# A change to a kernel

A Trainium2 kernel in raw Bass. Each change is traced through the code before it is run; then its result is given, and at the end why.

## The inputs

From the reference program:

~~~python
D_MODEL = 1024
BATCH = 1
SEQ = 256
DEPTH = 2
GRID_W = 64
CTX_LEN = 256
EPS = 1e-6
F32 = jnp.float32
SSD_HEADS = 8
SSD_HEAD_DIM = 64
SSD_INNER = SSD_HEADS * SSD_HEAD_DIM
SSD_GROUPS = 2
SSD_STATE = 128
SSD_CHUNK = 128
SSD_CONV = 3
SSD_GN = SSD_GROUPS * SSD_STATE
SSD_XB = SSD_INNER + SSD_GN
SSD_CONV_DIM = SSD_XB + SSD_GN
ATTN_HEADS = 8
ATTN_KV_HEADS = 2
ATTN_HEAD_DIM = 64
ATTN_Q_PER_KV = ATTN_HEADS // ATTN_KV_HEADS
ATTN_INNER = ATTN_HEADS * ATTN_HEAD_DIM
ATTN_KV_INNER = ATTN_KV_HEADS * ATTN_HEAD_DIM
ATTN_BLOCK = 128
ATTN_SCALE = ATTN_HEAD_DIM ** -0.5
ROPE_THETA = 10000.0
ROPE_AXIS_DIM = ATTN_HEAD_DIM // 2
HY_WIDTH = 512
HY_CONV = 3
HY_BANDS = 16
HY_EMB = 1 + 2 * HY_BANDS
HY_HIDDEN = 64
HY_FAST_DECAY_PCT = 0.3
HY_SLOW_DECAY_PCT = 1.5
HY_TARGET = 1e-2
D_MIX = SSD_INNER + ATTN_INNER + HY_WIDTH
D_FF = ((8 * D_MODEL // 3 + 255) // 256) * 256
N_MOD = 6
OFF_K = 0
OFF_V = OFF_K + ATTN_KV_INNER
OFF_XB = OFF_V + ATTN_KV_INNER
~~~

The reference program's inputs, by name, type and shape:

~~~text
x: float32 [1, 256, 1024]
c: float32 [1, 1024]
ctx: float32 [1, 256, 1024]
c_ctx: float32 [1024]
w_mod: float32 [2, 1024, 6144]
b_mod: float32 [2, 6144]
norm1_g: float32 [2, 1024]
w_in: float32 [2, 1024, 3856]
ssd_conv_w: float32 [2, 3, 1024]
ssd_conv_b: float32 [2, 1024]
ssd_a_log: float32 [2, 2, 8]
ssd_dt_bias: float32 [2, 2, 8]
ssd_d: float32 [2, 8]
ssd_norm_g: float32 [2, 512]
q_norm_g: float32 [2, 64]
k_norm_g: float32 [2, 64]
attn_norm_g: float32 [2, 512]
hy_conv_w: float32 [2, 3, 1536]
hy_conv_b: float32 [2, 1536]
hy_w1: float32 [2, 33, 64]
hy_b1: float32 [2, 64]
hy_freq: float32 [2, 64]
hy_w2: float32 [2, 64, 64]
hy_b2: float32 [2, 64]
hy_w3: float32 [2, 64, 1024]
hy_bias: float32 [2, 512]
hy_norm_g: float32 [2, 512]
w_out: float32 [2, 1536, 1024]
norm2_g: float32 [2, 1024]
w_gu: float32 [2, 1024, 5632]
w_down: float32 [2, 2816, 1024]
final_g: float32 [1024]
~~~

## The kernel

This version passes the check below. Parts that the changes do not touch are left out, as marked.

~~~python
import numpy as np
import concourse.bass as bass
from concourse import mybir
from contextlib import ExitStack
F32 = mybir.dt.float32
F32R = mybir.dt.float32r
ACT = mybir.ActivationFunctionType
ALU = mybir.AluOpType
AX_X = mybir.AxisListType.X
P = 128
D = 1024
L = 256
T = 2 * L
DEPTH = 2
KD = D // P
EPS = 1e-6
HEADS, HD = 8, 64
QKW = (HEADS + 2) * HD
GN = 256
NFREQ = 4
DFF = 2816
MODB = 6 * KD
CW = 256
OFF_K, OFF_XB, OFF_DT, OFF_C, OFF_Q, OFF_Z, OFF_HY = 0, 256, 1024, 1040, 1296, 1808, 2320
V_BMOD, V_N1, V_N2, V_SSDG, V_ATTG, V_HYG, V_SCB, V_HCB, V_FIN = 0, 48, 56, 64, 68, 72, 76, 84, 96
NA = 104
V_SCW, V_HCW, V_C, V_CC = NA, NA + 24, NA + 60, NA + 68
NB = 76
NV = NA + NB
W_IN = ([("xbc", OFF_XB + CW * i, i) for i in range(3)] + [("xbc", OFF_C, 3)]
# ... lines 31 to 33 left out
FFN = [(0, 6), (6, 5)]
STAGES = [("in", 15, 15), ("out", 8, 4), ("gu0", 12, 12), ("down0", 8, 4), ("gu1", 10, 10), ("down1", 8, 4)]
def plan():
    at, g, q = {}, 0, 0
    for l in range(DEPTH):
        for name, chunks, pairs in STAGES:
            at[l, name] = (g, q)
            g, q = g + chunks, q + pairs
    return at
PLAN = plan()
LAST_CHUNK = PLAN[DEPTH - 1, "down1"][0] + 7
HALF = 4 * CW
SMALL_LOADS = 18
CONV_CHUNKS = sum(kind in ("xbc", "hy") for kind, _, _ in W_IN)
CONV_BANK = (5, 6, 7, 0)
MODS = DEPTH * MODB // 2
MODS_BEFORE, MODS_IN, MODS_SSD, MODS_ATT = 9, 11, 8, 8
PV_BEFORE = (0, 8 * T // P)
def ffn_at(l, part):
    return l * sum(n for _, n in FFN) + sum(n for _, n in FFN[:part])
def constants():
# ... lines 55 to 80 left out
    row, col = np.repeat(np.arange(L // 64), 64).astype(f4), np.tile(np.arange(64), L // 64).astype(f4)
# ... lines 82 to 86 left out
def backbone(nc, x, c, ctx_in, c_ctx, w_mod, b_mod, norm1_g, w_in, ssd_conv_w, ssd_conv_b, ssd_a_log,
# ... lines 88 to 90 left out
    with ExitStack() as stack:
        base = (nc.sbuf_base + 63) // 64 * 64
        KB = 1024
        def at(name, kb, shape, dt=F32):
            return nc.alloc_sbuf_tensor_at(name, [P] + shape, dt, offset=base + int(kb * KB))
        def sem(name):
            return stack.enter_context(nc.semaphore(name))
        xT = at("xT", 0, [KD, T])
# ... lines 99 to 109 left out
        c_sq = at("c_sq", 184, [6, P])
        c_fwd = at("c_fwd", 187, [2, 6 * P])
        c_inv = at("c_inv", 193, [NFREQ, L])
        c_rope = at("c_rope", 197, [2, 2, HD])
        vecT = at("vecT", 198, [DEPTH, NV])
        modv = at("modv", 199.5, [DEPTH, MODB, 2])
        amod = at("amod", 200.25, [DEPTH, 2, KD, 2])
        qkg = at("qkg", 200.5, [DEPTH, 2, HD])
# ... lines 118 to 120 left out
        bc16 = at("bc16", 203, [DEPTH, 3, 16])
        cact = at("cact", 203.5, [KD, 2])
        hyc = at("hyc", 203.625, [4])
        (dtr, dab, dmx, dt, adt, cs, ncs, tot, wst, ecs, etot) = (
            at(n, 203.75 + 0.25 * i, [4, 16]) for i, n in enumerate(
                ("dtr", "dab", "dmx", "dt", "adt", "cs", "ncs", "tot", "wst", "ecs", "etot")))
# ... lines 127 to 130 left out
        t_w3, t_decay, t_hyb = at("t_w3", 168, [D]), at("t_decay", 172, [2, 512]), at("t_hyb", 176, [512])
        t_w1, t_w2, t_feats = at("t_w1", 182, [HD]), at("t_w2", 182.25, [HD]), at("t_feats", 182.5, [L])
        t_arg, t_k, t_h = at("t_arg", 64, [L]), at("t_k", 65, [L]), at("t_h", 66, [2, L])
        t_filt = at("t_filt", 68, [2, D])
        t_mod = at("t_mod", 84, [4, 512])
        t_sum, t_diff = at("t_sum", 76, [2, 512]), at("t_diff", 80, [2, 512])
# ... lines 137 to 140 left out
        stag = at("stag", 32, [DEPTH, 2, P])
# ... lines 142 to 153 left out
        em = at("em", 40, [4, T])
# ... lines 155 to 165 left out
        ps = stack.enter_context(nc.psum_tensor("ps", [P, 8, 512], F32))
        MOD, STAT = 4, 5
        ident, ones, trif, trib = (c_sq[:, i, :] for i in range(4))
# ... lines 169 to 173 left out
        m_full = [sem("m_full0"), sem("m_full1")]
        mod_done = sem("mod_done")
# ... lines 176 to 181 left out
        S = {name: sem(name) for name in (
# ... lines 183 to 194 left out
        class Program:
            def __init__(self, eng, me):
                self.eng, self.me = eng, me
                self.made, self.seen, self.points = {}, {}, 0
            def sig(self, ins, name):
                self.made[name] = self.made.get(name, 0) + 1
                ins.then_inc(S[name], 1)
            def after(self, name, k=1):
                if k == 0:
                    return
                self.seen[name] = self.seen.get(name, 0) + k
                self.eng.wait_ge(S[name], self.seen[name])
            def own(self, name):
                self.eng.wait_ge(S[name], self.made[name])
            def link(self, ins):
                self.sig(ins, f"{self.me}_link")
            def settle(self):
                self.own(f"{self.me}_link")
            def chain(self, ins):
                self.link(ins)
                self.settle()
            def barrier(self):
                self.points += 1
                self.eng.drain().then_inc(reached[self.me], 1)
                for e in ("pe", "act", "dve"):
                    if e != self.me:
                        self.eng.wait_ge(reached[e], self.points)
        def tokens(l):
            return T if l == 0 else L
        def tile_orders(d):
            return (2, 3, 0, 1) if d == 0 else (3, 2, 1, 0)
        updates = [(d, s, tile_orders(d)[s], tile_orders(d)[s + 1]) for d in range(2) for s in range(3)]
        def per_head(src, t, d):
            return src[:, t, 8 * d:8 * d + 8].unsqueeze(2).to_broadcast([P, 8, HD])
        def heads(ap):
            return ap.rearrange("p (h d) -> p h d", d=HD)
        block = stack.enter_context(nc.Block())
        @block.sync
        def _(sp):
            sp.dma_start(x_nat[:, 0:2, :], x[0].rearrange("(t p) d -> p t d", p=P)).then_inc(x_full, 16)
            sp.dma_start(x_nat[:, 2:4, :], ctx_in[0].rearrange("(t p) d -> p t d", p=P)).then_inc(x_full, 16)
            for dst, src in ((c_sq, k_sq), (c_fwd, k_fwd), (c_inv, k_inv), (c_rope, k_rope)):
                sp.dma_start(dst[:], src).then_inc(consts_full, 16)
            def load_mod(m, i=0):
                if m >= 2:
                    sp.wait_ge(mod_done, i * 2 + (m - 1))
                src = w_mod[m // 24].rearrange("(k p) n -> p k n", p=P)
                sp.dma_start(m_raw[:, m % 2, :].rearrange("p (k n) -> p k n", n=CW),
                             src[:, :, bass.ds(i * (2 * CW) + (m % 24) * CW, CW)]).then_inc(m_full[m % 2], 16)
            def load_w(g, src, nk, step=0):
                if g >= 2:
                    sp.wait_ge(w_lo_pool, step + (g - 1))
                    sp.wait_ge(w_lo_dve, step + (g - 1))
                sp.dma_start(w_raw[:, g % 2, 0:nk * CW].rearrange("p (k n) -> p k n", n=CW), src)\
                    .then_inc(w_full[g % 2], 16)
            def load_small(l):
                for dst, src in ((t_w1[0:33, :], hy_w1[l]), (t_w2[0:64, :], hy_w2[l]), (t_w3[0:64, :], hy_w3[l]),
                                 (hyc[0:64, 0:1], hy_b1[l].rearrange("(p o) -> p o", o=1)),
                                 (hyc[0:64, 1:2], hy_freq[l].rearrange("(p o) -> p o", o=1)),
                                 (hyc[0:64, 2:3], hy_b2[l].rearrange("(p o) -> p o", o=1)),
                                 (t_hyb[0:1, :], hy_bias[l].rearrange("(o n) -> o n", o=1)),
                                 (t_feats[0:33, :], k_feats), (t_decay[:], k_decay)):
                    sp.dma_start(dst, src).then_inc(hyw_full, 16)
                sp.dma_start(wdt[:], w_in[l].rearrange("(k p) n -> p k n", p=P)[:, :, OFF_DT:OFF_DT + 16])\
                    .then_inc(wdt_full, 16)
            def load_in(l, j):
                load_w(PLAN[l, "in"][0] + j, w_in[l].rearrange("(k p) n -> p k n", p=P)[:, :, W_IN[j][1]:W_IN[j][1] + CW], 8)
# ... lines 262 to 306 left out
            def split(g, step=0):
                pool.wait_ge(w_hi_done, step * 2 + (2 * g + 1))
                nc.gpsimd.tensor_tensor(w_lo[:, g % 2, 0:HALF], w_raw[:, g % 2, 0:HALF],
                                        w_hi[:, g % 2, 0:HALF].bitcast(F32), ALU.subtract).then_inc(w_lo_pool, 1)
# ... lines 311 to 324 left out
        def _(pe):
# ... lines 326 to 328 left out
            def mod_step(m, step, i=0):
                j, k = step // KD, step % KD
                if step == 0:
                    pe.wait_ge(m_full[m % 2], i * 16 + 16 * (m // 2 + 1))
                last = mm(ps[:, MOD, bass.ds(i * 8 + (4 * m + 2 * j), 2)], m_raw[:, m % 2, k * CW + j * P:k * CW + (j + 1) * P],
                          cact[:, k, :], start=(k == 0), stop=(k == KD - 1))
                if step == 2 * KD - 1:
                    last.then_inc(mod_done, 1)
            def mods(first, chunks):
                for m in range(first, first + chunks):
                    for step in range(2 * KD):
                        mod_step(m, step)
            def row_step(m, k0, count):
                if k0 == 0:
                    pe.wait_ge(m_full[m % 2], 16 * (m // 2 + 1))
                o = ps[0:2, 5, 0:CW]
                for k in range(k0, k0 + count):
                    last = mm(o, cact[:, k, :], m_raw[:, m % 2, k * CW:(k + 1) * CW], start=(k == 0), stop=(k == KD - 1))
                if k0 + count == KD:
                    last.then_inc(mod_done, 1)
            def turn_row(m):
                p.after("row_ready")
                for j in range(2):
                    i = 2 * m + j
                    last = transpose(ps[:, MOD, 2 * i:2 * i + 2], m_row[0:2, j * P:(j + 1) * P], ident[0:2, 0:2])
                p.sig(last, "row_turned")
            def product(g, q, first, final, nk, k0, n, hi, lo, step=0, half=0, token_tiles=None, mod=None):
                pe.wait_ge(w_lo_pool, step + (g + 1))
                pe.wait_ge(w_lo_dve, step + (g + 1))
# ... lines 358 to 384 left out
            def project(l, stage, nk, n):
                g0, q0 = PLAN[l, stage]
                with pe.Fori(0, 2) as i:
                    for j in range(4):
                        product(g0 + j, q0 + j // 2, j % 2 == 0, j % 2 == 1, nk, nk * (j % 2), n, f_hi, f_lo,
                                step=i * 4, half=i)
            def stats(n):
                for k in range(KD):
                    p.after("squares")
                    p.sig(mm(ps[:, STAT, 0:n], ones, sqr[:, k % 2, 0:n], start=(k == 0), stop=(k == KD - 1)), "square_summed")
            def to_features(nat, tiles):
                for f in range(4):
                    for t in range(tiles):
                        last = transpose(ps[:, f, t * P:(t + 1) * P], nat[:, t, f * P:(f + 1) * P], ident)
                    p.sig(last, "feat_psum")
            pe.wait_ge(consts_full, 64)
            pe.wait_ge(x_full, 32)
            for k in range(KD):
                if k >= 4:
                    p.after("xT_ready")
                for t in range(4):
                    last = transpose(ps[:, k % 4, t * P:(t + 1) * P], x_nat[:, t, k * P:(k + 1) * P], ident)
                p.sig(last, "x_transposed")
            for l in range(DEPTH):
                n = tokens(l)
                tiles = n // P
                pe.wait_ge(hyw_full, 16 * 9 * (l + 1))
                p.sig(mm(ps[0:64, 6, 0:L], t_w1[0:33, :], t_feats[0:33, :], start=True, stop=True), "filt_psum")
                stats(T)
                p.after("sine_ready")
                p.sig(mm(ps[0:64, 7, 0:L], t_w2[0:64, :], t_h[0:64, 0, :], start=True, stop=True), "filt_psum")
                if l == 0:
                    pe.wait_ge(small_full, 16 * SMALL_LOADS)
                    for i in range(DEPTH):
                        transpose(ps[:, 6, i * NV:i * NV + NA], stag[0:NA, i, 0, :], ident[0:NA, 0:NA])
                        last = transpose(ps[:, 6, i * NV + NA:(i + 1) * NV], stag[0:NB, i, 1, :], ident[0:NB, 0:NB])
                    p.sig(last, "vec_transposed")
                    p.after("cact_ready")
                    for m in range(8):
                        pe.wait_ge(m_full[m % 2], 16 * (m // 2 + 1))
                        for k in range(KD):
                            last = mm(ps[0:2, m // 2, (m % 2) * CW:(m % 2 + 1) * CW], cact[:, k, :],
                                      m_raw[:, m % 2, k * CW:(k + 1) * CW], start=(k == 0), stop=(k == KD - 1))
                        last.then_inc(mod_done, 1)
                    for b in range(4):
                        p.after("mod_rows_copied")
                        for j in range(4):
                            i = 4 * b + j
                            last = transpose(ps[:, MOD, 2 * i:2 * i + 2], t_mod[0:2, b, j * P:(j + 1) * P], ident[0:2, 0:2])
                    p.sig(last, "first_mods")
                p.after("sine_ready")
                for t in range(2):
                    for j in range(2):
                        last = mm(ps[:, 2 * t + j, :], t_h[0:64, 1, t * P:(t + 1) * P], t_w3[0:64, j * 512:(j + 1) * 512],
                                  start=True, stop=True)
                p.sig(last, "filt_psum")
                p.after("taps_ready")
                for b, col, src in ((0, 0, t_sum), (1, P, t_sum), (2, 4 * P, t_diff), (3, 3 * P, t_diff), (6, 5 * P, t_sum)):
                    for t in range(2):
                        last = mm(ps[:, b, :], c_fwd[:, t, col:col + P], src[:, t, :], start=(t == 0), stop=(t == 1))
                p.sig(last, "spectra_psum")
                pe.wait_ge(wdt_split, l + 1)
                p.after("spec_ready")
                for k in range(KD):
                    if l == 0 and k < MODS_BEFORE - 8:
                        mods(8 + k, 1)
                    p.after("h_ready")
                    mm(ps[0:16, 6, :], wdt_hi[:, k, :], h_hi[:, k, :], start=(k == 0), stop=False)
                    mm(ps[0:16, 6, :], wdt_lo[:, k, :], h_hi[:, k, :], start=False, stop=False)
                    last = mm(ps[0:16, 6, :], wdt_hi[:, k, :], h_lo[:, k, :], start=False, stop=(k == KD - 1))
                p.sig(last, "dt_psum")
                g0, q0 = PLAN[l, "in"]
                for j, (kind, col, idx) in enumerate(W_IN):
                    wide = T if kind == "xbc" and idx < 3 else n
                    product(g0 + j, q0 + j, True, True, 8, 0, wide, h_hi, h_lo,
                            token_tiles={"z": tiles, "q": tiles, "kv": 4}.get(kind),
                            mod=(MODS_BEFORE + j, 0) if l == 0 and j < MODS_IN else None)
                    if j == 0:
                        p.after("dt_rows")
                        for t in range(4):
                            last = transpose(ps[:, 7, t * 16:(t + 1) * 16], csT[0:16, t * P:(t + 1) * P], ident[0:16, 0:16])
                        p.sig(last, "dt_turned")
                p.barrier()
                p.after("adt_ready")
                for t in range(4):
                    mm(ps[:, 6, t * 16:t * 16 + 8], trif, adt[:, t, 0:8], start=True, stop=True)
                    mm(ps[:, 6, t * 16 + 8:t * 16 + 16], trib, adt[:, t, 8:16], start=True, stop=True)
                    last = mm(ps[:, 6, 64 + t * 16:64 + t * 16 + 16], ones, adt[:, t, :], start=True, stop=True)
                p.sig(last, "cums_psum")
                for t in range(4):
# ... lines 475 to 512 left out
                def update_psum(u):
                    t = updates[u][2]
                    p.after("xw_ready")
                    for gr in range(2):
                        last = mm(ps[:, 5 + 2 * (u % 2), gr * 256:(gr + 1) * 256], bnat[:, t, gr * P:(gr + 1) * P],
                                  mt[:, u % 2, gr * 256:(gr + 1) * 256], start=True, stop=True)
                    p.sig(last, "state_psum")
# ... lines 520 to 615 left out
            for k in range(KD):
                p.after("y_fin_ready")
                for t in range(2):
                    last = transpose(ps[:, (k // 4) * 2 + t, (k % 4) * P:(k % 4 + 1) * P], y_fin[:, k, t * P:(t + 1) * P], ident)
                p.sig(last, "y_fin_psum")
        @block.scalar
        def _(act):
            A = nc.scalar.activation
            p = Program(act, "act")
            loads = []
            for row, v, cnt in ((V_BMOD, b_mod, 48), (V_N1, norm1_g, 8), (V_N2, norm2_g, 8), (V_SSDG, ssd_norm_g, 4),
                                (V_ATTG, attn_norm_g, 4), (V_HYG, hy_norm_g, 4), (V_SCB, ssd_conv_b, 8),
                                (V_HCB, hy_conv_b, 12)):
                loads.append((stag[row:row + cnt, :, 0, :], v.rearrange("l (j p) -> j l p", p=P)))
            for row, v, cnt in ((V_SCW, ssd_conv_w, 24), (V_HCW, hy_conv_w, 36)):
                loads.append((stag[row - NA:row - NA + cnt, :, 1, :], v.rearrange("l w (j p) -> (w j) l p", p=P)))
            for row, v, half in ((V_FIN, final_g, 0), (V_C - NA, c[0], 1), (V_CC - NA, c_ctx, 1)):
                loads.append((stag[row:row + 8, :, half, :],
                              v.rearrange("(j o p) -> j o p", o=1, p=P).to_broadcast([8, DEPTH, P])))
            for dst, v, cnt in ((bc16[:, :, 0, :], ssd_dt_bias.rearrange("l d h -> l (d h)"), 16),
                                (bc16[:, :, 1, :], ssd_a_log.rearrange("l d h -> l (d h)"), 16),
                                (bc16[:, :, 2, 0:8], ssd_d, 8), (qkg[:, :, 0, :], q_norm_g, HD), (qkg[:, :, 1, :], k_norm_g, HD)):
                loads.append((dst, v.rearrange("(o l) h -> o l h", o=1).to_broadcast([P, DEPTH, cnt])))
            assert len(loads) == SMALL_LOADS, len(loads)
            for dst, src in loads:
                act.dma_start(dst, src).then_inc(small_full, 16)
            def norm(n, src):
                for k in range(KD):
                    if k >= 2:
                        p.after("square_summed")
                    p.sig(A(sqr[:, k % 2, 0:n], src[:, k, 0:n], ACT.Square), "squares")
                p.after("square_summed", 2)
                p.chain(A(lnt[:, 0:n], ps[:, STAT, 0:n], ACT.Ln, scale=1.0 / D, bias=eps1[:, 0:1]))
                p.sig(A(rstd[:, 0:n], lnt[:, 0:n], ACT.Exp, scale=-0.5), "rstd_ready")
            def modulate_h(l, which, n, k0=0, k1=KD):
                for k in range(k0, k1):
                    p.after("hf_ready")
                    if k >= 2:
                        p.after("h_ready")
                    for s in range(n // L):
                        tok = slice(s * L, (s + 1) * L)
                        ins = A(hm[:, k % 2, tok], hf[:, k % 2, tok], ACT.Identity, scale=amod[:, l, which, k, s:s + 1],
                                bias=modv[:, l, 24 * which + k, s:s + 1])
                    p.sig(ins, "hm_ready")
                    p.own("hm_ready")
                    p.sig(A(h_hi[:, k, 0:n], hm[:, k % 2, 0:n], ACT.Copy), "h_hi_ready")
                if k1 == KD:
                    p.after("h_ready", 2)
            def sine(i):
                p.after("arg_ready")
                p.sig(A(t_h[0:64, i, :], t_arg[0:64, :], ACT.Sin), "sine_ready")
            def round_features(l, blk0, gcol, n):
                for f in range(4):
                    p.after("feat_psum")
                    p.sig(A(f_hi[:, blk0 + f, 0:n], ps[:, f, 0:n], ACT.Identity, scale=vecT[:, l, gcol + f:gcol + f + 1]), "f_hi_ready")
            def token_rms(nat, scratch, tiles, name):
                for t in range(tiles):
                    p.chain(A(scratch, nat[:, t, :], ACT.Square, accum_out=st4[:, t:t + 1]))
                p.chain(A(st4[:, 0:tiles], st4[:, 0:tiles], ACT.Ln, scale=1.0 / 512, bias=eps1[:, 0:1]))
                p.sig(A(st4[:, 0:tiles], st4[:, 0:tiles], ACT.Exp, scale=-0.5), name)
            def copy_row(m):
                act.wait_ge(mod_done, m + 1)
                if m > MODS_BEFORE + MODS_IN:
                    p.after("row_turned")
                p.sig(A(m_row[0:2, :], ps[0:2, 5, 0:CW], ACT.Copy), "row_ready")
            def round_w(g, step=0, half=0):
                act.wait_ge(w_full[g % 2], half * 16 + 16 * (g // 2 + 1))
                if g >= 2:
                    act.wait_ge(w_used, step + (g - 1))
                for a in (0, HALF):
                    A(w_hi[:, g % 2, a:a + HALF], w_raw[:, g % 2, a:a + HALF], ACT.Copy).then_inc(w_hi_done, 1)
            p.after("eps_ready")
            for k in range(KD):
                p.after("x_transposed")
                p.sig(A(xT[:, k, :], ps[:, k % 4, :], ACT.Copy), "xT_ready")
            for l in range(DEPTH):
                n = tokens(l)
                tiles = n // P
                norm(T, xT)
                sine(0)
                if l == 0:
                    p.after("vec_transposed")
                    p.link(A(vecT[:].rearrange("p l v -> p (l v)"), ps[:, 6, 0:DEPTH * NV], ACT.Copy))
                    act.wait_ge(small_full, 16 * SMALL_LOADS)
                    p.link(A(bc16[:, :, 1, :], bc16[:, :, 1, :], ACT.Exp))
                    p.settle()
                    A(cact[:, :, 0], vecT[:, 0, V_C:V_C + 8], ACT.Silu)
                    p.sig(A(cact[:, :, 1], vecT[:, 0, V_CC:V_CC + 8], ACT.Silu), "cact_ready")
                    sine(1)
                    round_w(0)
                    for b in range(4):
                        act.wait_ge(mod_done, 2 * b + 2)
                        p.sig(A(t_mod[0:2, b, :], ps[0:2, b, :], ACT.Copy), "mod_rows_copied")
                    round_w(1)
                    modulate_h(0, 0, T)
                else:
                    modulate_h(1, 0, T, 0, 2)
                    sine(1)
                    modulate_h(1, 0, T, 2)
                g0, q0 = PLAN[l, "in"]
                waiting = None
                for j, (kind, col, idx) in enumerate(W_IN):
                    g, q = g0 + j, q0 + j
                    b = 2 * (q % 2)
                    round_w(g + 2)
                    if kind in ("xbc", "hy"):
                        act.wait_ge(w_used, g + 1)
                        for jj in range(2):
                            blk = 2 * idx + jj
                            if kind == "xbc":
                                wide = T if idx < 3 else n
                                dst, wc, bc = xbc[:, blk, 0:wide], V_SCW + 8 + blk, V_SCB + blk
                            else:
                                wide = n
                                dst = (hyv, x1, x0)[blk // 4][:, blk % 4, 0:n]
                                wc, bc = V_HCW + 12 + blk, V_HCB + blk
                            A(dst, ps[:, b + jj, 0:wide], ACT.Identity, scale=vecT[:, l, wc:wc + 1],
                              bias=vecT[:, l, bc:bc + 1]).then_inc(conv_init, 1)
                    if waiting is not None:
                        wq, wi, ww = waiting
                        act.wait_ge(pair_free[wq % 2], wq // 2 + 1)
                        p.link(A(xbc[:, 2 * wi:2 * wi + 2, 0:ww], xbc[:, 2 * wi:2 * wi + 2, 0:ww], ACT.Silu))
                    waiting = (q, idx, T if idx < 3 else n) if kind == "xbc" else None
                    if kind == "z":
                        act.wait_ge(w_used, g + 1)
# ... lines 741 to 809 left out
                def round_stage(stage):
                    g0 = PLAN[l, stage][0]
                    last = l == DEPTH - 1 and stage == "down1"
                    with act.Fori(0, 1 if last else 2) as i:
                        for j in range(4):
                            round_w(g0 + j + 2, i * 4, i * 2)
                    if last:
                        for j in range(4, 6):
                            round_w(g0 + j + 2)
# ... lines 819 to 822 left out
                for part, (c0, cnt) in enumerate(FFN):
                    g0, q0 = PLAN[l, f"gu{part}"]
                    bg = 2 * (q0 % 2)
                    with act.Fori(0, cnt) as i:
# ... lines 827 to 829 left out
                        act.wait_ge(pair_free[(q0 + 1) % 2], i + ((q0 + 1) // 2 + 1))
                        A(f_hi[:, bass.ds(i * 2, 2), 0:n], hidden[:, :, 0:n], ACT.Copy).then_inc(ffn_hi, 1)
                    round_stage(f"down{part}")
                p.barrier()
            norm(L, xT)
        @block.vector
        def _(dve):
            V = nc.vector
            TT, TS, STT = V.tensor_tensor, V.tensor_scalar, V.scalar_tensor_tensor
            p = Program(dve, "dve")
            def normed(n, k0=0, k1=KD):
                if k0 == 0:
                    p.after("rstd_ready")
                def rest(k):
                    p.after("h_hi_ready")
                    p.sig(TT(h_lo[:, k, 0:n], hm[:, k % 2, 0:n], h_hi[:, k, 0:n].bitcast(F32), ALU.subtract), "h_ready")
                for k in range(k0, k1):
                    if k >= 2:
                        rest(k - 2)
                    p.sig(TT(hf[:, k % 2, 0:n], xT[:, k, 0:n], rstd[:, 0:n], ALU.mult), "hf_ready")
                if k1 == KD:
                    rest(KD - 2)
                    rest(KD - 1)
            def split_w(g, step=0):
                dve.wait_ge(w_hi_done, step * 2 + (2 * g + 2))
                TT(w_lo[:, g % 2, HALF:2 * HALF], w_raw[:, g % 2, HALF:2 * HALF],
                   w_hi[:, g % 2, HALF:2 * HALF].bitcast(F32), ALU.subtract).then_inc(w_lo_dve, 1)
            def split_features(l, blk0, gcol, n):
                for f in range(4):
                    p.after("feat_psum")
                    p.after("f_hi_ready")
                    STT(out=f_lo[:, blk0 + f, 0:n], in0=ps[:, f, 0:n], scalar=vecT[:, l, gcol + f:gcol + f + 1],
                        in1=f_hi[:, blk0 + f, 0:n].bitcast(F32), op0=ALU.mult, op1=ALU.subtract)
            def read_mod(l, b0, b1):
                o = l * 2 * MODB
                src = ps[:, MOD, o:o + 2 * MODB].rearrange("p (b s) -> p b s", s=2)
                for s in range(2):
                    p.link(TT(modv[:, l, b0:b1, s], src[:, b0:b1, s], vecT[:, l, V_BMOD + b0:V_BMOD + b1], ALU.add))
                p.settle()
            def scale_mod(l, which):
                for s in range(2):
                    p.link(STT(out=amod[:, l, which, :, s], in0=modv[:, l, 24 * which + 8:24 * which + 16, s], scalar=1.0,
                               in1=vecT[:, l, V_N1 + 8 * which:V_N1 + 8 * which + 8], op0=ALU.add, op1=ALU.mult))
                p.settle()
            def residual(l, stage, gate_blk, n):
                g0, q0 = PLAN[l, stage]
                def two_pairs(i, splits):
                    for pr in range(2):
                        q = q0 + pr
                        b = 2 * (q % 2)
                        if splits > 2 * pr:
                            split_w(g0 + 2 * pr + 2, i * 4)
                        dve.wait_ge(w_used, i * 4 + (g0 + 2 * pr + 2))
                        for jj in range(2):
                            blk = 2 * pr + jj
                            for s in range(n // L):
                                res = xT[:, bass.ds(i * 4 + blk, 1), s * L:(s + 1) * L].rearrange("p o n -> p (o n)")
                                ins = STT(out=res, in0=ps[:, b + jj, s * L:(s + 1) * L],
                                          scalar=modv[:, l, bass.ds(i * 4 + (blk + gate_blk), 1), s:s + 1].rearrange("p o s -> p (o s)"),
                                          in1=res, op0=ALU.mult, op1=ALU.add)
                        ins.then_inc(pair_free[q % 2], 1)
                        if splits > 2 * pr:
                            split_w(g0 + 2 * pr + 3, i * 4)
                last = g0 + 7 == LAST_CHUNK
                with dve.Fori(0, 1 if last else 2) as i:
                    two_pairs(i, 4)
                if last:
                    two_pairs(1, 2)
            p.sig(V.memset(eps1[:, 0:1], EPS), "eps_ready")
            def argument(l, i):
                p.after("filt_psum")
                if i == 1:
                    dve.wait_ge(S["sine_ready"], 2 * l + 1)
                p.chain(TS(t_arg[0:64, :], ps[0:64, 6 + i, 0:L], hyc[0:64, 2 * i:2 * i + 1], hyc[0:64, 1:2], ALU.add, ALU.mult))
                p.chain(TS(t_k[0:64, :], t_arg[0:64, :], 0.15915494309189535, 12582912.0, ALU.mult, ALU.add))
                p.chain(TS(t_k[0:64, :], t_k[0:64, :], 12582912.0, None, ALU.subtract))
                for part in (6.28125, 1.9350051879882812e-03, 3.0199159819567e-07):
                    p.chain(STT(out=t_arg[0:64, :], in0=t_k[0:64, :], scalar=-part, in1=t_arg[0:64, :], op0=ALU.mult, op1=ALU.add))
                p.sig(TS(t_arg[0:64, :], t_arg[0:64, :], 3.1415925, -3.1415925, ALU.min, ALU.max), "arg_ready")
            for l in range(DEPTH):
                n = tokens(l)
                tiles = n // P
                argument(l, 0)
                if l == 0:
                    argument(l, 1)
                    p.after("cact_ready")
                    p.link(TS(bc16[:, :, 1, :], bc16[:, :, 1, :], -1.0, None, ALU.mult))
                    p.link(TS(qkg[:, :, 0, :], qkg[:, :, 0, :], HD ** -0.5, None, ALU.mult))
                    p.settle()
                    p.after("first_mods")
                    read_mod(0, 0, 16)
                    scale_mod(0, 0)
                    split_w(0)
                    split_w(1)
                    normed(T, 0, 2)
                else:
                    dve.wait_ge(mod_done, MODS)
                    read_mod(1, 0, MODB)
                    scale_mod(1, 0)
                    scale_mod(1, 1)
                    normed(T, 0, 2)
                    argument(l, 1)
                p.after("filt_psum")
                for t in range(2):
                    for j in range(2):
                        p.link(TT(t_filt[:, t, j * 512:(j + 1) * 512], ps[:, 2 * t + j, :], t_decay[:, t, :], ALU.mult))
                p.settle()
                p.chain(V.memset(t_filt[0:1, 0, 512:1024], 0.0))
                p.link(TT(t_sum[:], t_filt[:, :, 0:512], t_filt[:, :, 512:1024], ALU.add))
                p.link(TT(t_diff[:], t_filt[:, :, 0:512], t_filt[:, :, 512:1024], ALU.subtract))
                p.settle()
                p.sig(TT(t_sum[0:1, 0, :], t_sum[0:1, 0, :], t_hyb[0:1, :], ALU.add), "taps_ready")
                p.own("taps_ready")
                normed(T, 2, 6)
                p.after("spectra_psum")
                V.tensor_copy(spec[:, 0:4, :], ps[:, 0:4, :])
                p.sig(V.tensor_copy(spec[:, 4, :], ps[:, 6, :]), "spec_ready")
                normed(T, 6)
                p.after("dt_psum")
                p.sig(V.tensor_copy(csT[0:16, :], ps[0:16, 6, :]), "dt_rows")
                p.after("dt_turned")
                p.link(TT(dtr[:], ps[:, 7, 0:64].rearrange("p (t i) -> p t i", i=16),
                          bc16[:, l, 0:1, :].to_broadcast([P, 4, 16]), ALU.add))
                g0, q0 = PLAN[l, "in"]
                blocks = l * 2 * CONV_CHUNKS
                for j, (kind, col, idx) in enumerate(W_IN):
                    g, q = g0 + j, q0 + j
                    b = 2 * (q % 2)
                    split_w(g + 2)
                    if kind in ("xbc", "hy"):
                        wide = T if kind == "xbc" and idx < 3 else n
                        cols = []
                        for jj in range(2):
                            blk = 2 * idx + jj
                            dst = xbc[:, blk, 0:wide] if kind == "xbc" else (hyv, x1, x0)[blk // 4][:, blk % 4, 0:n]
                            w0, w2 = (V_SCW + blk, V_SCW + 16 + blk) if kind == "xbc" else (V_HCW + blk, V_HCW + 24 + blk)
                            cols.append((dst.rearrange("p (s t) -> p s t", t=L),
                                         ps[:, b + jj, 0:wide].rearrange("p (s t) -> p s t", t=L), w0, w2))
                        for d3, p3, w0, w2 in cols:
                            blocks += 1
                            dve.wait_ge(conv_init, blocks)
                            p.link(STT(out=d3[:, :, 1:L], in0=p3[:, :, 0:L - 1], scalar=vecT[:, l, w0:w0 + 1],
                                       in1=d3[:, :, 1:L], op0=ALU.mult, op1=ALU.add))
# ... lines 973 to 977 left out
                        if kind == "hy" and 2 <= idx < 4:
                            dve.wait_ge(pair_free[q % 2], q // 2 + 1)
                            s = slice(2 * (idx - 2), 2 * (idx - 2) + 2)
                            TT(hyv[:, s, 0:n], hyv[:, s, 0:n], x1[:, s, 0:n], ALU.mult)
                    elif kind in ("kv", "q"):
                        dve.wait_ge(w_used, g + 1)
                        for bb in range(2 if kind == "kv" else tiles // 2):
                            src = ps[:, b + bb, :].rearrange("p (t n) -> p t n", t=2)
                            tt = slice(2 * bb, 2 * bb + 2)
                            if kind == "kv":
                                V.tensor_copy(v_nat[:, tt, :], src[:, :, 128:256])
                                ins = V.tensor_copy(qk[:, tt, 512:QKW], src[:, :, 0:128])
                            else:
                                ins = V.tensor_copy(qk[:, tt, idx * CW:(idx + 1) * CW], src)
                        ins.then_inc(pair_free[q % 2], 1)
                p.barrier()
                p.sig(STT(out=dab[:], in0=dtr[:], scalar=-1.0, in1=dtr[:], op0=ALU.mult, op1=ALU.max), "dt_abs")
                p.chain(TS(dtr[:], dtr[:], 0.0, None, ALU.max))
                p.after("softplus_tail")
                p.chain(TT(dt[:], dt[:], dtr[:], ALU.add))
                p.sig(TT(adt[:], dt[:], bc16[:, l, 1:2, :].to_broadcast([P, 4, 16]), ALU.mult), "adt_ready")
                p.after("cums_psum")
                sums = ps[:, 6, 0:P].rearrange("p (a t i) -> p a t i", a=2, i=16)
                p.link(V.tensor_copy(cs[:], sums[:, 0]))
                p.link(V.tensor_copy(tot[:], sums[:, 1]))
                p.settle()
                p.link(TS(ncs[:], cs[:], -1.0, None, ALU.mult))
                p.sig(TT(wst[:], tot[:], cs[:], ALU.subtract), "decays_arg")
                p.after("xs_transposed", 4)
                V.tensor_copy(bnat[:, 0:2, :], ps[:, 5, :].rearrange("p (t n) -> p t n", t=2))
                p.sig(V.tensor_copy(bnat[:, 2:4, :], ps[:, 7, :].rearrange("p (t n) -> p t n", t=2)), "bnat_ready")
                p.after("g_cst_ready")
                p.link(TT(wst[:], wst[:], dt[:], ALU.mult))
                p.settle()
                for h in range(HEADS + 1):
                    if h < HEADS:
                        p.after("cum_rows")
                        if h >= 2:
                            p.own("mt_ready")
                        for d in range(2):
                            for t in range(tiles):
                                ins = STT(out=em[:, 2 * (h % 2) + d, t * P:(t + 1) * P], in0=ps[:, 6 + d, t * P:(t + 1) * P],
                                          scalar=ncs[:, t, d * 8 + h:d * 8 + h + 1], in1=c_sq[:, 4 + d, :],
                                          op0=ALU.add, op1=ALU.add)
                        p.sig(ins, "diff_ready")
                    if h > 0:
                        hh = h - 1
                        p.after("decay_exp")
                        if hh >= 2:
                            p.after("y_head_done")
                        for d in range(2):
                            for t in range(tiles):
                                ins = STT(out=mt[:, 2 * (hh % 2) + d, t * P:(t + 1) * P],
                                          in0=em[:, 2 * (hh % 2) + d, t * P:(t + 1) * P],
                                          scalar=dt[:, t, d * 8 + hh:d * 8 + hh + 1], in1=gT[:, hh // 4, t, :],
                                          op0=ALU.mult, op1=ALU.mult)
                        p.sig(ins, "mt_ready")
                p.after("y_head_done", 2)
                for t in range(tiles):
                    p.chain(TT(heads(ysum[:, t, :]), heads(xsn[:, t, :]),
                               bc16[:, l, 2, 0:8].unsqueeze(2).to_broadcast([P, 8, HD]), ALU.mult))
                    p.link(TT(ysum[:, t, :], ysum[:, t, :], ps[:, t, :], ALU.add))
                p.settle()
                def weigh(u):
                    d, s, t, _ = updates[u]
                    p.sig(TT(heads(mt[:, u % 2, :]), heads(xsn[:, t, :]), per_head(wst, t, d), ALU.mult), "xw_ready")
                def add_state(u):
                    d, t = updates[u][0], updates[u][3]
                    if t < tiles:
                        p.after("yoff_psum")
                        p.sig(TT(heads(yo[:]), heads(ps[:, 6, :]), per_head(ecs, t, d), ALU.mult), "yoff_read")
                        p.own("yoff_read")
                        p.chain(TT(ysum[:, t, :], ysum[:, t, :], yo[:], ALU.add))
                weigh(0)
                weigh(1)
                for u, (d, s, t, _) in enumerate(updates):
                    new, old = mt[:, 2 + u % 2, :], mt[:, 3 - u % 2, :]
                    if s > 0:
                        p.own("state_ready")
                        p.chain(TT(heads(new), heads(old), per_head(etot, t, d), ALU.mult))
                    p.after("state_psum")
# ... lines 1059 to 1121 left out
                for i in range(8 * tiles + 2):
# ... lines 1123 to 1134 left out
                    if i >= 9 and (i - 1) % 8 == 0 or i == 8 * tiles + 1:
                        t = (i - 2) // 8 if i == 8 * tiles + 1 else (i - 9) // 8
                        if i == 8 * tiles + 1 or t < tiles - 1:
                            dve.wait_ge(S["pv_done"], PV_BEFORE[l] + 8 * (t + 1))
                            dve.wait_ge(S["probs_ready"], PV_BEFORE[l] + 8 * (t + 1))
                            s8 = slice((t % 2) * 8, (t % 2) * 8 + 8)
                            p.chain(V.reciprocal(sm[:, 2, s8], sm[:, 1, s8]))
# ... lines 1142 to 1184 left out
                if l == 0:
                    dve.wait_ge(mod_done, MODS_BEFORE + MODS_IN)
                    read_mod(0, 16, MODB)
                    scale_mod(0, 1)
# ... lines 1189 to 1191 left out
                for part, (c0, cnt) in enumerate(FFN):
# ... lines 1193 to 1195 left out
                    with dve.Fori(0, cnt) as i:
                        split_w(g0 + 2, i * 2)
                        dve.wait_ge(pair_free[q0 % 2], i + (q0 // 2 + 1))
                        dve.wait_ge(w_used, i * 2 + (g0 + 2))
                        TT(hidden[:, :, 0:n], gate[:, :, 0:n], ps[:, bu:bu + 2, 0:n], ALU.mult).then_inc(pair_free[(q0 + 1) % 2], 1)
                        split_w(g0 + 3, i * 2)
                        dve.wait_ge(pair_free[(q0 + 1) % 2], i + ((q0 + 1) // 2 + 1))
                        dve.wait_ge(ffn_hi, i + (f0 + 1))
                        TT(f_lo[:, bass.ds(i * 2, 2), 0:n], hidden[:, :, 0:n],
                           f_hi[:, bass.ds(i * 2, 2), 0:n].bitcast(F32), ALU.subtract).then_inc(ffn_lo, 1)
                        dve.wait_ge(ffn_lo, i + (f0 + 1))
                    residual(l, f"down{part}", 40, n)
                p.barrier()
# ... lines 1209 to 1217 left out
_INS = ["x", "c", "ctx", "c_ctx", "w_mod", "b_mod", "norm1_g", "w_in", "ssd_conv_w", "ssd_conv_b", "ssd_a_log",
# ... lines 1219 to 1221 left out
_CONSTS = ["sq", "fwd", "inv", "feats", "decay", "rope"]
def kernel(**inputs):
# ... lines 1224 to 1228 left out
    for name, a in [(n, inputs[n]) for n in _INS] + [(f"const_{n}", tables[n].astype(np.float32)) for n in _CONSTS]:
        a = np.ascontiguousarray(a)
        arrays[f"in_{name}_dram"] = a
        args.append(nc.dram_tensor(f"in_{name}_dram", a.shape, mybir.dt.from_np(a.dtype), kind="ExternalInput").ap())
    args.append(nc.dram_tensor("out_0_dram", (1, L, D), F32, kind="ExternalOutput").ap())
# ... lines 1234 to 1237 left out
~~~

## The check

Each version is built for the chip and then run in the instruction-level simulator with its race detector on. The run must end, and the outputs must be finite and agree with the reference within bounds. A version can fail by a data race, a semaphore race, a deadlock, NaN or inf, wrong values, a read of memory that it has not written, or a refusal by the build. The simulator fills memory that was never written with NaN and refuses most reads of bytes that still belong to an earlier tile.

## Change 1, to the kernel above

~~~diff
--- before.py
+++ after.py
@@ -410,15 +410,28 @@
                 tiles = n // P
                 pe.wait_ge(hyw_full, 16 * 9 * (l + 1))
                 p.sig(mm(ps[0:64, 6, 0:L], t_w1[0:33, :], t_feats[0:33, :], start=True, stop=True), "filt_psum")
+                p.after("sine_ready")
+                p.sig(mm(ps[0:64, 7, 0:L], t_w2[0:64, :], t_h[0:64, 0, :], start=True, stop=True), "filt_psum")
                 stats(T)
                 p.after("sine_ready")
-                p.sig(mm(ps[0:64, 7, 0:L], t_w2[0:64, :], t_h[0:64, 0, :], start=True, stop=True), "filt_psum")
+                for t in range(2):
+                    for j in range(2):
+                        last = mm(ps[:, 2 * t + j, :], t_h[0:64, 1, t * P:(t + 1) * P], t_w3[0:64, j * 512:(j + 1) * 512],
+                                  start=True, stop=True)
+                p.sig(last, "filt_psum")
                 if l == 0:
                     pe.wait_ge(small_full, 16 * SMALL_LOADS)
                     for i in range(DEPTH):
-                        transpose(ps[:, 6, i * NV:i * NV + NA], stag[0:NA, i, 0, :], ident[0:NA, 0:NA])
-                        last = transpose(ps[:, 6, i * NV + NA:(i + 1) * NV], stag[0:NB, i, 1, :], ident[0:NB, 0:NB])
+                        transpose(ps[:, MOD, i * NV:i * NV + NA], stag[0:NA, i, 0, :], ident[0:NA, 0:NA])
+                        last = transpose(ps[:, MOD, i * NV + NA:(i + 1) * NV], stag[0:NB, i, 1, :], ident[0:NB, 0:NB])
                     p.sig(last, "vec_transposed")
+                p.after("taps_ready")
+                for b, col, src in ((0, 0, t_sum), (1, P, t_sum), (2, 4 * P, t_diff), (3, 3 * P, t_diff), (6, 5 * P, t_sum)):
+                    for t in range(2):
+                        last = mm(ps[:, b, :], c_fwd[:, t, col:col + P], src[:, t, :], start=(t == 0), stop=(t == 1))
+                p.sig(last, "spectra_psum")
+                p.after("spec_ready")
+                if l == 0:
                     p.after("cact_ready")
                     for m in range(8):
                         pe.wait_ge(m_full[m % 2], 16 * (m // 2 + 1))
@@ -432,23 +445,11 @@
                             i = 4 * b + j
                             last = transpose(ps[:, MOD, 2 * i:2 * i + 2], t_mod[0:2, b, j * P:(j + 1) * P], ident[0:2, 0:2])
                     p.sig(last, "first_mods")
-                p.after("sine_ready")
-                for t in range(2):
-                    for j in range(2):
-                        last = mm(ps[:, 2 * t + j, :], t_h[0:64, 1, t * P:(t + 1) * P], t_w3[0:64, j * 512:(j + 1) * 512],
-                                  start=True, stop=True)
-                p.sig(last, "filt_psum")
-                p.after("taps_ready")
-                for b, col, src in ((0, 0, t_sum), (1, P, t_sum), (2, 4 * P, t_diff), (3, 3 * P, t_diff), (6, 5 * P, t_sum)):
-                    for t in range(2):
-                        last = mm(ps[:, b, :], c_fwd[:, t, col:col + P], src[:, t, :], start=(t == 0), stop=(t == 1))
-                p.sig(last, "spectra_psum")
                 pe.wait_ge(wdt_split, l + 1)
-                p.after("spec_ready")
                 for k in range(KD):
+                    p.after("h_ready")
                     if l == 0 and k < MODS_BEFORE - 8:
                         mods(8 + k, 1)
-                    p.after("h_ready")
                     mm(ps[0:16, 6, :], wdt_hi[:, k, :], h_hi[:, k, :], start=(k == 0), stop=False)
                     mm(ps[0:16, 6, :], wdt_lo[:, k, :], h_hi[:, k, :], start=False, stop=False)
                     last = mm(ps[0:16, 6, :], wdt_hi[:, k, :], h_lo[:, k, :], start=False, stop=(k == KD - 1))
@@ -639,11 +640,13 @@
             assert len(loads) == SMALL_LOADS, len(loads)
             for dst, src in loads:
                 act.dma_start(dst, src).then_inc(small_full, 16)
-            def norm(n, src):
+            def norm(n, src, between=None):
                 for k in range(KD):
                     if k >= 2:
                         p.after("square_summed")
                     p.sig(A(sqr[:, k % 2, 0:n], src[:, k, 0:n], ACT.Square), "squares")
+                if between is not None:
+                    between()
                 p.after("square_summed", 2)
                 p.chain(A(lnt[:, 0:n], ps[:, STAT, 0:n], ACT.Ln, scale=1.0 / D, bias=eps1[:, 0:1]))
                 p.sig(A(rstd[:, 0:n], lnt[:, 0:n], ACT.Exp, scale=-0.5), "rstd_ready")
@@ -691,27 +694,22 @@
             for l in range(DEPTH):
                 n = tokens(l)
                 tiles = n // P
-                norm(T, xT)
                 sine(0)
+                norm(T, xT, between=lambda: sine(1))
                 if l == 0:
                     p.after("vec_transposed")
-                    p.link(A(vecT[:].rearrange("p l v -> p (l v)"), ps[:, 6, 0:DEPTH * NV], ACT.Copy))
+                    p.link(A(vecT[:].rearrange("p l v -> p (l v)"), ps[:, MOD, 0:DEPTH * NV], ACT.Copy))
                     act.wait_ge(small_full, 16 * SMALL_LOADS)
                     p.link(A(bc16[:, :, 1, :], bc16[:, :, 1, :], ACT.Exp))
                     p.settle()
                     A(cact[:, :, 0], vecT[:, 0, V_C:V_C + 8], ACT.Silu)
                     p.sig(A(cact[:, :, 1], vecT[:, 0, V_CC:V_CC + 8], ACT.Silu), "cact_ready")
-                    sine(1)
                     round_w(0)
                     for b in range(4):
                         act.wait_ge(mod_done, 2 * b + 2)
                         p.sig(A(t_mod[0:2, b, :], ps[0:2, b, :], ACT.Copy), "mod_rows_copied")
                     round_w(1)
-                    modulate_h(0, 0, T)
-                else:
-                    modulate_h(1, 0, T, 0, 2)
-                    sine(1)
-                    modulate_h(1, 0, T, 2)
+                modulate_h(l, 0, T)
                 g0, q0 = PLAN[l, "in"]
                 waiting = None
                 for j, (kind, col, idx) in enumerate(W_IN):
@@ -910,25 +908,7 @@
                 n = tokens(l)
                 tiles = n // P
                 argument(l, 0)
-                if l == 0:
-                    argument(l, 1)
-                    p.after("cact_ready")
-                    p.link(TS(bc16[:, :, 1, :], bc16[:, :, 1, :], -1.0, None, ALU.mult))
-                    p.link(TS(qkg[:, :, 0, :], qkg[:, :, 0, :], HD ** -0.5, None, ALU.mult))
-                    p.settle()
-                    p.after("first_mods")
-                    read_mod(0, 0, 16)
-                    scale_mod(0, 0)
-                    split_w(0)
-                    split_w(1)
-                    normed(T, 0, 2)
-                else:
-                    dve.wait_ge(mod_done, MODS)
-                    read_mod(1, 0, MODB)
-                    scale_mod(1, 0)
-                    scale_mod(1, 1)
-                    normed(T, 0, 2)
-                    argument(l, 1)
+                argument(l, 1)
                 p.after("filt_psum")
                 for t in range(2):
                     for j in range(2):
@@ -940,11 +920,25 @@
                 p.settle()
                 p.sig(TT(t_sum[0:1, 0, :], t_sum[0:1, 0, :], t_hyb[0:1, :], ALU.add), "taps_ready")
                 p.own("taps_ready")
-                normed(T, 2, 6)
                 p.after("spectra_psum")
                 V.tensor_copy(spec[:, 0:4, :], ps[:, 0:4, :])
                 p.sig(V.tensor_copy(spec[:, 4, :], ps[:, 6, :]), "spec_ready")
-                normed(T, 6)
+                if l == 0:
+                    p.after("cact_ready")
+                    p.link(TS(bc16[:, :, 1, :], bc16[:, :, 1, :], -1.0, None, ALU.mult))
+                    p.link(TS(qkg[:, :, 0, :], qkg[:, :, 0, :], HD ** -0.5, None, ALU.mult))
+                    p.settle()
+                    p.after("first_mods")
+                    read_mod(0, 0, 16)
+                    scale_mod(0, 0)
+                    split_w(0)
+                    split_w(1)
+                else:
+                    dve.wait_ge(mod_done, MODS)
+                    read_mod(1, 0, MODB)
+                    scale_mod(1, 0)
+                    scale_mod(1, 1)
+                normed(T)
                 p.after("dt_psum")
                 p.sig(V.tensor_copy(csT[0:16, :], ps[0:16, 6, :]), "dt_rows")
                 p.after("dt_turned")
@@ -1010,16 +1004,6 @@
                 p.link(TT(wst[:], wst[:], dt[:], ALU.mult))
                 p.settle()
                 for h in range(HEADS + 1):
-                    if h < HEADS:
-                        p.after("cum_rows")
-                        if h >= 2:
-                            p.own("mt_ready")
-                        for d in range(2):
-                            for t in range(tiles):
-                                ins = STT(out=em[:, 2 * (h % 2) + d, t * P:(t + 1) * P], in0=ps[:, 6 + d, t * P:(t + 1) * P],
-                                          scalar=ncs[:, t, d * 8 + h:d * 8 + h + 1], in1=c_sq[:, 4 + d, :],
-                                          op0=ALU.add, op1=ALU.add)
-                        p.sig(ins, "diff_ready")
                     if h > 0:
                         hh = h - 1
                         p.after("decay_exp")
@@ -1032,6 +1016,16 @@
                                           scalar=dt[:, t, d * 8 + hh:d * 8 + hh + 1], in1=gT[:, hh // 4, t, :],
                                           op0=ALU.mult, op1=ALU.mult)
                         p.sig(ins, "mt_ready")
+                    if h < HEADS:
+                        p.after("cum_rows")
+                        if h >= 2:
+                            p.own("mt_ready")
+                        for d in range(2):
+                            for t in range(tiles):
+                                ins = STT(out=em[:, 2 * (h % 2) + d, t * P:(t + 1) * P], in0=ps[:, 6 + d, t * P:(t + 1) * P],
+                                          scalar=ncs[:, t, d * 8 + h:d * 8 + h + 1], in1=c_sq[:, 4 + d, :],
+                                          op0=ALU.add, op1=ALU.add)
+                        p.sig(ins, "diff_ready")
                 p.after("y_head_done", 2)
                 for t in range(tiles):
                     p.chain(TT(heads(ysum[:, t, :]), heads(xsn[:, t, :]),
~~~

### Trace

1. Hunks in order.
- PE a: the `t_w2` matmul (bank 7) moves before `stats(T)` (bank 5); the `t_w3` matmuls (banks 0-3) follow; vec transposes move from bank 6 to bank `MOD` = 4; spectra (banks 0-3, 6) and `p.after("spec_ready")` move before the mod rows.
- PE b: old blocks removed; `mods(8 + k, 1)` now follows `h_ready`.
- ACT a: `norm` gains `between`.
- ACT b: `sine(0)` before `norm`, `sine(1)` inside it; `vecT` copied from bank 4; one `modulate_h(l, 0, T)`.
- DVE a: `argument(l, 0)`, `argument(l, 1)`, then taps.
- DVE b: spec copy, then mod reads, then `normed(T)` whole.
- DVE c: the `mt` block comes before the `em` block in the head loop.

2. Does layer 0's opening form a cycle? PE: filt 1. DVE `argument(0,0)` gives arg_ready 1. ACT `sine(0)` gives sine_ready 1. PE: filt 2, then `stats`. DVE `argument(0,1)` waits filt 2 and sine_ready ≥ 1, gives arg_ready 2. ACT squares k=0..7 wait square_summed up to 6, all supplied by `stats`. `sine(1)` waits arg_ready 2, which is independent of `stats`. PE waits sine_ready 2, gives filt 3, vec_transposed. DVE gives taps_ready, PE spectra_psum, DVE spec_ready. ACT gives cact_ready after vec_transposed alone. PE mod rows need spec_ready and cact_ready, both available. No cycle.

3. Continuing: ACT `round_w(0)` needs `w_full[0]` only; copies b=0..3 wait mod_done 2, 4, 6, 8; PE turns rows, first_mods; DVE `read_mod(0, 0, 16)`, `split_w(0)` waits w_hi_done 2, `split_w(1)` waits 4, given by `round_w(1)`, which precedes `modulate_h`. `normed(T)`: hf 0, hf 1, `rest(0)` waits h_hi_ready 1; ACT k=0 needs hf_ready 1; ACT k=2 needs hf_ready 3 and h_ready 1, both issued. k=7: ACT has waited h_ready 6, then 2 more, total 8. Counts per layer are unchanged (filt 3, sine 2, arg 2); layer 1 waits sine_ready ≥ 3, met by `sine(0)` of layer 1.

4. Bank 4. The vec transposes write columns 0..360 (NV = 104 + 76 = 180), inside 512. Earlier x transposes use `k % 4`, banks 0-3, so bank 4 is untouched. ACT reads it after vec_transposed; the copy is settled before cact_ready; PE's mod transposes into bank 4 follow `p.after("cact_ready")`. `mods(8,1)` writes columns 32..36; DVE `read_mod` reads columns 0..32 and settles before `normed`; PE's `p.after("h_ready")` now precedes `mods`, which closes that bank conflict. Stale vec data stays in columns 192..360.

5. Banks 0-3. Last xT copies (k=4..7) against the `t_w3` matmuls: the Square of `xT[:, k]` and sine_ready 2 come later on ACT, and PE waits sine_ready 2. DVE reads them after filt 3, settles, signals taps_ready; spectra overwrite after that. The spec copy of banks 0-3 carries no signal, but spec_ready sits on the next DVE instruction, a pairing unchanged. Mod rows into `ps[0:2, m // 2]` follow `p.after("spec_ready")`. Banks 6 and 7: `argument` reads are chained before arg_ready, which precedes sine_ready 2 and spectra. The dt matmuls in bank 6 follow spec_ready. Bank 5 is read by `Ln` with no moved writer.

6. `t_arg` and tables. `argument(l,1)` rewrites `t_arg` after sine_ready 2l+1; `sine(1)` reads after arg_ready. `Sin` between Square and Ln can matter only for table loads; the Trainium skill, ScalarE: Activation LUTs, states a compiler pass places a load before each activation needing one.

7. SBUF aliasing, from printed offsets: `t_filt` [2,1024] fp32 at 68..76 KiB, `t_sum` 76..80, `t_diff` 80..84, `t_mod` 84..92. These are disjoint. `t_mod` is now written after spectra. The offsets of `spec`, `h_hi`, `h_lo`, `hf`, `hm`, `sqr`, `lnt`, `rstd`, `m_raw`, `w_hi` are left out. Previously `normed(T, 2, 6)` and h chunks 0..3 ran before spectra; now all h writes follow spec_ready, a later and tighter placement. `sqr`, `lnt`, `rstd` now overlap in time with `t_h`, `t_filt`; `spec` is now written before `t_mod`. Whether any alias is not printed.

8. Layer 1 reads: `amod`, `modv` are written and settled on DVE before hf_ready 1; ACT reads them after `p.after("hf_ready")`. `dve.wait_ge(mod_done, MODS)` stays, MODS = 48, met during layer 0. `vecT`, `bc16`, `qkg` are touched by DVE only after cact_ready; the filter code reads `t_decay`, `t_hyb`, `hyc`, ordered through PE's `hyw_full` wait and filt_psum.

9. Head loop, new order. h=0: em(0) after cum_rows 1, diff_ready 1. h=1: decay_exp 1, mt(0), mt_ready made 1; cum_rows 2, em(1) into slots 2,3. h=2: mt(1); `own("mt_ready")` waits 2, covering mt(0)'s read of em slots 0,1 before em(2) overwrites them. h=7: mt(6), em(7). h=8: mt(7). `mt` slot reuse keeps `p.after("y_head_done")` for hh ≥ 2. ACT's exp of em(h-2) is covered by decay_exp h-1 and h. The `em` write-after-read is closed.

10. Can the swap deadlock? New edge: mt(h-1) before em(h), so decay_exp h is needed before diff_ready h+1, and y_head_done h-2 before em(h). The old order needed cum_rows h+1 before mt(h-1), so PE could not have required mt_ready h before cum_rows h+1; the new order still supplies diff_ready h earlier for banks 6, 7. y_head_done h-2 (head h-3) needs mt(h-3), issued long before; it blocks only if PE places cum rows far ahead. The old order supplied mt(h-2) only after em(h-1); PE's cum(h) needs diff of h-1, given at iteration h-1 after y(h-3-1). A PE order cum(h), y(h-2) or y(h-1) later runs. ACT's exp and the PE head loop are left out.

11. Did the swap drop an incidental order? Old: mt(0) followed cum_rows 2 and em(1). New: mt(0) follows cum_rows 1 and decay_exp 1. It reads `gT`, `dt`, `em`; `g_cst_ready` and `settle` precede the loop. `mt` has no printed earlier writer in layer 0 and a barrier precedes it in layer 1. New order em(h) after y_head_done adds order only.

12. `mods(8,1)` waits `m_full[0]` ≥ 16·5 = 80; SP loads m=8 after mod_done 7, already given. mod_done 9 arrives later than before, delaying load m=10 only; the SP sequence at lines 262-306 is left out, and `wdt_split` and w chunks 0, 1 were already required before `mods(8,1)`. New: spec_ready is needed before mod_done 1; `hyw_full` was already waited before any mod row, so SP cannot have those loads behind mod_done.

13. Weighing. No printed line yields a cycle, an unordered access or a wrong count. The riskiest new accesses are the bank 4 reuse, closed by `p.after("cact_ready")` before the mod transposes and `p.after("h_ready")` before `mods`, and the mod rows in banks 0-3, closed by `p.after("spec_ready")`. Remaining risk lies in unprinted SBUF offsets (a possible race) and the unprinted head loops (a possible deadlock). The forecast is a pass.

Verdict before the run: it passes the check (chance of passing: 77 in 100).

### Result

The version passed the check.

## Why change 1 passed

A near version failed with a data race:

~~~text
PsumBankConflict: PSUM bank conflict (core 0): PE WRITE(ps) and the earlier DVE READ(ps) both use PSUM bank 4, partitions 0-31, and nothing orders them: the earlier instruction is DVE instruction #29 and engine PE is only synchronized with DVE instructions through #25.
Prior Instruction I-7613 : DVE TensorTensor out=[dt.float32@modv_69_set+1:[[192, 128], [2, 16]]] in=[dt.float32@ps_set+2049:[[4096, 128], [2, 16]], dt.float32@vecT_68_set:[[360, 128], [1, 16]]] op=AluOpType.add  update:S[dve_link]++1
[cut]
~~~

From that version to this one:

~~~diff
--- before.py
+++ after.py
@@ -448,7 +448,7 @@
                 pe.wait_ge(wdt_split, l + 1)
                 for k in range(KD):
+                    p.after("h_ready")
                     if l == 0 and k < MODS_BEFORE - 8:
                         mods(8 + k, 1)
-                    p.after("h_ready")
                     mm(ps[0:16, 6, :], wdt_hi[:, k, :], h_hi[:, k, :], start=(k == 0), stop=False)
                     mm(ps[0:16, 6, :], wdt_lo[:, k, :], h_hi[:, k, :], start=False, stop=False)
~~~

It holds because every moved PSUM access keeps a semaphore path to the previous user of its bank. The weakest place is bank 4 (`MOD`) in layer 0. DVE's `read_mod(0, 0, 16)` reads columns 0..31, and `mods(8 + k, 1)` at k = 0 writes from column 32 (`4 * m + 2 * j`, m = 8). The columns differ, but the Trainium skill, PSUM — Partial Sum Buffer, states that two engines collide on one bank and quadrant whatever the address. The message agrees: same bank, partitions 0-31, unordered.

In the earlier kernel `p.after("taps_ready")` and `p.after("spec_ready")` protected `mods`, because DVE ran `read_mod` before raising both. The change puts `read_mod` after `spec_ready`, so that cover is gone. The near version kept `mods` ahead of `p.after("h_ready")`. Its message names I-7613, the add into `modv` that `read_mod` issues, as DVE #29, with PE synchronized only through #25. The PE instruction is cut; it is likely the first matmul of `mods(8, 1)`.

This version waits `h_ready` first. DVE raises it in `rest(0)` of `normed(T)`, after the `p.settle()` that ends `read_mod`, so the read has completed. The pass is a simulator result; the chip was not run.

The trace in hindsight. Step 4 decided it: it saw that `h_ready` ahead of `mods` closes the bank 4 conflict, the very pair the near version hit.

Step 12: "mod_done 9 arrives later than before, delaying load m=10 only" is false; `load_mod` waits `mod_done` ≥ m − 1 and the count is cumulative, so loads m = 10 to 47 all sit behind it.

Steps 7, 10, 11 and 12 rested on left-out lines (SBUF offsets, the PE and ACT head loops, `mt`'s writers, SP's order); step 8's "met during layer 0" did too. Step 7's "`sqr`, `lnt`, `rstd` now overlap in time with `t_h`, `t_filt`" is too broad: `rstd` was already live across the filter code in the earlier kernel, and `sqr` is finished before `t_filt` is written, since PE raises the third `filt_psum` after `stats(T)`. The pass settles the alias and deadlock doubts in the simulator only.

To carry over. When a DVE read of a PSUM bank moves later than the signal that PE used to wait on, find the wait that now orders PE's next write to that bank, even where the columns are disjoint.
